# A change to a kernel

A Trainium2 kernel in raw Bass. Each change is traced through the code before it is run; then its result is given, and at the end why.

## The inputs

From the reference program:

~~~python
D_MODEL = 1024
BATCH = 1
SEQ = 1024
DEPTH = 1
RET_HEADS = 4
RET_HEAD_DIM = 128
RET_WIDTH = RET_HEADS * RET_HEAD_DIM
RET_CHUNK = 128
ROPE_BASE = 10000.0
SGU_GROUPS = 4
SGU_GROUP_DIM = 128
SGU_WIDTH = SGU_GROUPS * SGU_GROUP_DIM
SGU_CHUNK = 128
MIX_WIDTH = RET_WIDTH + SGU_WIDTH
PROJ_WIDTH = 4 * RET_WIDTH + 2 * SGU_WIDTH
D_FF = 2816
CONV_WIDTH = 3
EPS = 1e-6
_first_inputs = first_inputs
_narrow_inputs = first_inputs
D_MIX = D_MODEL
CONV_CH = D_MIX // 2
CONV_GROUPS = 8
N_HEADS = 8
HEAD_DIM = 64
ATT_CH = N_HEADS * HEAD_DIM
CONV_WIDTH_2 = 31
GRID_W = 64
MAX_KH = 8
KW = 16
PROJ_OUT = 3 * CONV_CH + 4 * ATT_CH
_first_inputs_2 = second_inputs
_narrow_inputs_2 = second_inputs
SB_HEADS = D_MODEL // (2 * HEAD_DIM)
SWA_HEADS = D_MODEL // (2 * HEAD_DIM)
SWA_KV_HEADS = max(1, SWA_HEADS // 4)
SB_WIDTH = SB_HEADS * HEAD_DIM
SWA_WIDTH = SWA_HEADS * HEAD_DIM
SWA_KV_WIDTH = SWA_KV_HEADS * HEAD_DIM
MIX_WIDTH_3 = SB_WIDTH + SWA_WIDTH
BLOCK = 128
def setup_inputs(seed=0):
    out = dict(first_inputs(seed))
    for name, value in second_inputs(seed + 1).items():
        if name != "x":
            out[name + "_2"] = value
    for name, value in third_inputs(seed + 2).items():
        if name != "x":
            out[name + "_3"] = value
    return out
def setup_inputs(seed=0):
    import zlib
    import numpy as np
    out = dict(_drawn_inputs(seed))
    spreads = {}
    factors = {}
    for name, (base, spread) in spreads.items():
        noise = np.random.default_rng([zlib.crc32(name.encode()), seed]).standard_normal(out[name].shape)
        drawn = base * np.exp(spread * noise) if base else spread * noise
        out[name] = __import__('jax').numpy.asarray(drawn.astype(out[name].dtype))
    for name, factor in factors.items():
        out[name] = (out[name] * factor).astype(out[name].dtype)
    return out
~~~

## The kernel

This version passes the check below. Parts that the changes do not touch are left out, as marked.

~~~python
from contextlib import ExitStack, contextmanager
import concourse.bass as bass
from concourse import mybir
import numpy as np
ALU = mybir.AluOpType
ACT = mybir.ActivationFunctionType
F32 = mybir.dt.float32
F32R = mybir.dt.float32r
BF16 = mybir.dt.bfloat16
AX_X = mybir.AxisListType.X
P = 128
S = 1024
# ... lines 13 to 15 left out
CH = 128
NCH = S // CH
# ... lines 18 to 21 left out
EPS = 1e-6
# ... lines 23 to 40 left out
BAND = 2 * CH
# ... lines 42 to 44 left out
    at = 0
# ... lines 46 to 56 left out
def shape_constants():
    f = np.float32
    i = np.arange(P)
    parts = [
# ... lines 61 to 70 left out
    at = 0
# ... lines 72 to 81 left out
    for h in range(RET_HEADS):
        lg = np.log(1.0 - 2.0 ** (-5.0 - h))
        diff = pos[None, :] - pos[:, None]
        scale = P ** -0.5
# ... lines 86 to 148 left out
    def to(self, name, *at):
        return self._tell(1, name, at)
    def landed(self, name, *at):
        return self._tell(16, name, at)
    def on(self, name, *at):
        value = self.values[(name, *at)] if self.values else 1
        return self.semaphore(name), value
# ... lines 156 to 158 left out
    def wait_ge(self, sem, value):
        if self.passed.get(sem.name, 0) < value:
            self.passed[sem.name] = value
            self.e.wait_ge(sem, value)
B1, MLP1, B2, B3, MLP3 = 0, 32, 98, 136, 162
N_TILES = 228
PAIRS = 4
def sb_tile(name, p):
    return B3 + 14 + p if name == "wq" else B3 + 2 + 3 * p + ("v", "k", "q").index(name)
# ... lines 168 to 177 left out
        first, step = {"a": (0, 2), "b": (1, 2), "z": (8, 1), "pw": (12, 1), "q": (14, 4), "v": (15, 4), "k": (16, 4),
                       "gate": (17, 4)}[name]
# ... lines 180 to 242 left out
class Memory:
    def __init__(self, nc, psum):
        self.nc, self.psum = nc, psum
        self.place = {}
        at = self.at
        self.x = at("residual", 16512, [P, KD, S])
        self.h_hi = at("h_hi", 56288, [P, KD, S], F32R)
        self.h_lo = at("h_lo", 89056, [P, KD, S], F32R)
# ... lines 251 to 255 left out
        Y, Z = 146400, 179168
# ... lines 257 to 311 left out
        W = Z + 12288
        self.sq = [at(f"sb_q{i}", W + 4096 * i, [P, S]) for i in range(2)]
        self.sk = [at(f"sb_k{i}", W + 16384 + 4096 * i, [P, S]) for i in range(2)]
        self.svtok = [at(f"sb_vtok{i}", W + 24576 + 4096 * i, [P, S]) for i in range(2)]
        self.left = [at(f"sb_left{i}", W + 32768 + 2080 * i, [P, HALF + 4]) for i in range(2)]
        self.square = at("attn_square", W + 12288, [P, HALF])
        self.kvt = at("kv_t", W + 28672, [P, S])
        self.svraw = self.y[:, 4, :]
        self.beta = [at(f"sb_beta{i}", o, [P, HALF])
                     for i, o in enumerate((Y + 5 * 4096, Y + 5 * 4096 + 2048, W + 8192, W + 10240))]
        self.n6_acc = self.y[:, 6, :]
        self.spt = [at(f"sb_pt{i}", Y + 7 * 4096 + 2048 * i, [P, HALF]) for i in range(2)]
        self.wbias = [at(f"swa_bias{i}", W + 16384 + 2048 * i, [P, 2, BAND]) for i in range(2)]
        self.wprob = [at(f"swa_p{i}", W + at_p, [P, 2, BAND]) for i, at_p in enumerate((24576, 26624, 20480))]
        self.wpt = [at(f"swa_pt{i}", W + 28672 + 2048 * i, [P, 2, 2, CH]) for i in range(2)]
        self.total = at("swa_total", W + 32768, [P, S])
        self.l1_last = at("l1_last", Z, [P, S])[:]
        self.eps_mean = at("eps_mean", 55232, [P, P])
        self.eps_square = at("eps_square", 55744, [P, 1])
        self.l3_acc = (at("l3_acc0", Z + 45056, [P, HALF])[:], self.c("mean512", HALF))
        self.unread = self.l3_acc[0]
# ... lines 333 to 336 left out
    def at(self, name, offset, shape, dt=F32):
        return self.nc.alloc_sbuf_tensor_at(name, shape, dt, offset=offset)
# ... lines 339 to 347 left out
    def block(self, buf, n):
        at = n % 2 * HALF
# ... lines 350 to 363 left out
        at = CONST_COLS[name]
        return self.common[:, at:at + n]
    def v(self, name, i=0):
        at = VEC[name] + i
        return self.vec[:, at:at + 1]
# ... lines 369 to 383 left out
        at, end = (NCH - 1 - qb) * CH, S
# ... lines 385 to 388 left out
STICK = stick_chunks()
STICK_DONE = [i for i, (qb, hh, _, _, _, last) in enumerate(STICK) if last and hh == 1 and qb % 4 == 3]
class TensorProgram:
    def __init__(self, nc, mem, s):
        self.q, self.pe, self.m, self.on, self.to = Queue(nc.tensor), nc.tensor, mem, s.on, s.to
# ... lines 394 to 400 left out
        self.m.place[made] = self.m.banks(first, n)
# ... lines 402 to 412 left out
    def gemm(self, out, n_k, w_hi, w_lo, at, src, steps={}):
# ... lines 414 to 427 left out
    def project_pair(self, h_hi, h_lo, emptied0, emptied1, between=None, parts=tuple(range(KD))):
        pe, t = self.pe, self.tile
        self.q.wait_ge(*self.on("w_lo", t))
        out = [self.acc(("proj", t), emptied0), self.acc(("proj", t + 1), emptied1)]
        together = KD - 3
        order = [(n, j) for j in range(2) for n in range(2)] + [(n, j) for n in range(2, together) for j in range(2)]
        order += [(n, j) for j in range(2) for n in range(together, KD)]
        for n, j in order:
            k = parts[n]
            if (n, j) == (2, 0) and between is not None:
                between()
            self.q.wait_ge(*self.on("w_lo", t + j))
            w_hi, w_lo = self.weights(t + j)
            for part, (w, low) in enumerate(((w_hi, 0), (w_lo, 0), (w_hi, 1))):
                if part == 0:
                    self.q.wait_ge(*self.on(*h_hi(k)))
                if part == 2:
                    self.q.wait_ge(*self.on(*h_lo(k)))
                for half, s in halves():
                    ins = pe.matmul(out[j][:, s], w[:, k, :], self.h(k, low)[:, s],
                                    start=(n == 0 and part == 0), stop=(n == KD - 1 and part == 2))
            if n == KD - 1:
                ins.then_inc(*self.to("proj", t + j))
        self.tile += 2
# ... lines 452 to 465 left out
    def project_pair_halves(self, h_hi, h_lo, emptied0, emptied1, steps):
# ... lines 467 to 471 left out
        for half, s in halves():
            for k, j in (first, second)[half]:
# ... lines 474 to 476 left out
                for part, (w, low) in enumerate(((w_hi, 0), (w_lo, 0), (w_hi, 1))):
                    if part == 0:
                        self.q.wait_ge(*self.on(*h_hi(k, half)))
                    if part == 2:
                        self.q.wait_ge(*self.on(*h_lo(k, half)))
# ... lines 482 to 523 left out
        pe, q, m, on, to = self.pe, self.q, self.m, self.on, self.to
# ... lines 525 to 528 left out
        at = REL_PAD
# ... lines 530 to 583 left out
    def gating(self):
        m, q, on, to = self.m, self.q, self.on, self.to
# ... lines 586 to 595 left out
        def mix(g):
# ... lines 597 to 599 left out
            for n in range(NCH):
                c = slice(n * CH, (n + 1) * CH)
# ... lines 602 to 608 left out
            self.project(("dve_u0", g), steps={3: lambda: mean(g), 6: lambda: variance(g)})
        turn(SGU_GROUPS - 1)
        mix(SGU_GROUPS - 1)
# ... lines 612 to 619 stand in the diff
        self.q.wait_ge(*self.on(*ready))
        self.column_mean("mean128", first, (f"pe_{name}_shift",), (f"dve_{name}_pre", KD - 1))
    def shifted_mean(self, name, acc):
# ... lines 623 to 626 left out
    def shifted_sums(self, name, total, last, squares):
# ... lines 628 to 653 left out
        m, q, on, name = self.m, self.q, self.on, plan.name
# ... lines 655 to 677 left out
        m, q, on, name, first = self.m, self.q, self.on, plan.name, plan.first["up", c]
# ... lines 679 to 749 left out
    def half_part(self, plan, g, side, n, k, out, half):
        m, block = self.m, plan.first["down", g] + 2 * side + n // 2
# ... lines 752 to 766 left out
    def second_part(self, plan, g, half, n, k, out):
        m, block = self.m, plan.first["down", g] + 2 * half + n // 2
# ... lines 769 to 775 left out
        m, q, on, to = self.m, self.q, self.on, self.to
# ... lines 777 to 786 left out
    def neighbourhood(self):
        m, q, on, to = self.m, self.q, self.on, self.to
# ... lines 789 to 803 left out
        rest = self.background([(t, 2 * ((t - B2) % 2), (evicted[MIXER2[t - B2][0]], MIXER2[t - B2][1]))
                                for t in range(first, last + 1)])
        self.run(rest, 12)
        for step in range(rows + 2):
# ... lines 808 to 876 left out
        at = (r % 8) * GRID_W
# ... lines 878 to 890 left out
        q, m, on, to = self.q, self.m, self.on, self.to
# ... lines 892 to 915 left out
        q, m, on, to = self.q, self.m, self.on, self.to
# ... lines 917 to 925 left out
    def background(self, jobs):
        for t, first_bank, emptied in jobs:
# ... lines 928 to 931 left out
            for k in range(KD):
                for part, (w, low) in enumerate(((w_hi, 0), (w_lo, 0), (w_hi, 1))):
                    for half, s in halves():
                        ins = self.pe.matmul(out[:, s], w[:, k, :], self.h(k, low)[:, s],
                                             start=(k == 0 and part == 0), stop=(k == KD - 1 and part == 2))
                        if k == KD - 1 and part == 2 and half == 1:
                            ins.then_inc(*self.to("proj", t))
# ... lines 939 to 945 stand in the diff
        for d in range(end):
            p, e = divmod(d, n_pairs)
            own, other = ((2, 0) if p % 2 == 0 else (0, 2))
            if e == 0:
                if p < PAIRS - 1:
                    t = sb_tile("v", p + 1)
                    rest = self.background([(t, own, ("act_svraw", p + 1)), (t + 1, other, ("act_sk", p + 1)),
                                            (t + 2, own, ("act_sq", p + 1))])
                else:
                    t = sb_tile("wq", 0)
                    rest = self.background([(t, 0, ("act_wq", 0)), (t + 1, 2, ("act_wq", 1))])
# ... lines 957 to 973 left out
        for _ in rest:
# ... lines 975 to 978 left out
        rest = self.background([(sb_tile("wq", 2), 2, ("act_wq", 2))])
        for step in range(2, PAIRS * NCH + OUT):
            if step < PAIRS * NCH:
                self.window_scores(step)
            if step == MEAN:
# ... lines 984 to 996 stand in the diff
        for _ in range(n):
            next(rest, None)
# ... lines 999 to 1001 left out
    def stick_scores(self, d):
        m, q, steps = self.m, self.q, (2 * d, 2 * d + 1)
        q.wait_ge(*self.on("act_sk", d // (len(STICK) // 2)))
        q.wait_ge(*self.on("act_sq", d // (len(STICK) // 2)))
        at = [divmod(step, len(STICK)) for step in steps]
        z = [self.take(("pe_sz", p, i), 4 + i % 2, 1, ("act_beta", p, i)) for p, i in at]
        for hh, (p, i) in enumerate(at):
# ... lines 1009 to 1012 left out
            if not first:
                ins.then_inc(*self.to("pe_sz", p, i))
        if first:
            for hh, (p, i) in enumerate(at):
                self.pe.matmul(z[hh][:, 0:CH], m.bar_b[:], m.turned_b[:], start=False, stop=True,
                               skip_group_check=True).then_inc(*self.to("pe_sz", p, i))
    def stick_turn(self, step):
        p, i = divmod(step, len(STICK))
        out = self.take(("pe_sturn", p, i), 6, 1, ("act_sturn", p, i))
        self.q.wait_ge(*self.on("dve_sprob", p, i))
        self.transposes(out, self.m.beta[i % 4], n=STICK[i][3] // CH).then_inc(*self.to("pe_sturn", p, i))
# ... lines 1024 to 1030 left out
        at = qb % 4 * CH
# ... lines 1032 to 1057 left out
    def window_out(self, step):
        p, n = divmod(step, NCH)
        m = self.m
        if n % 2 == 0:
            self.w_out = self.take(("pe_wout", p, n // 2), 7, 1, ("act_wout", p, n + 1))
        self.q.wait_ge(*self.on("act_v2"))
        self.q.wait_ge(*self.on("act_wturn", p, n))
        ks, at, g = range(2) if n else range(1, 2), n % 2 * CH, 64 * (p // 2)
        for kb in ks:
            for a in range(2):
                ins = self.pe.matmul(self.w_out[64 * a:64 * a + 64, at:at + CH], m.v2[:, n - 1 + kb, g:g + 64],
# ... lines 1069 to 1074 stand in the diff
    def __init__(self, nc, mem, s):
        self.q, self.act, self.m, self.on, self.to = Queue(nc.scalar), nc.scalar, mem, s.on, s.to
        self.next_split = 0
# ... lines 1078 to 1085 left out
    def rsqrt(self, src, out, eps, summed, told, loaded=False):
        if not loaded:
            self.act.preload_act_table_set("natural_log_exp_and_others")
        for half, s in halves():
            self.q.wait_ge(*self.on(*summed, half))
            self.act.activation(out[:, s], src[:, s], ACT.Ln, bias=self.m.c(f"eps{eps}", 1)).then_inc(
                *self.to(told[0] + "_ln", *told[1:], half))
            self.q.wait_ge(*self.on(told[0] + "_ln", *told[1:], half))
            self.act.activation(out[:, s], out[:, s], ACT.Exp, scale=-0.5).then_inc(*self.to(*told, half))
    def half_rsqrt(self, half, src, out, eps, summed, told):
# ... lines 1096 to 1099 left out
        self.act.activation(out, out, ACT.Exp, scale=-0.5).then_inc(*self.to(told, half))
    def half_square(self, n, half, index):
        m, s = self.m, slice(half * HALF, half * HALF + HALF)
        self.q.wait_ge(*self.on(f"dve_{n}_acc", index - 2))
        self.act.activation((m.n_buf0, m.n_buf1)[index % 2][:, s], m.x[:, index, s], ACT.Square).then_inc(
# ... lines 1105 to 1123 left out
    def first_norm(self):
        m, q, on, to = self.m, self.q, self.on, self.to
        q.wait_ge(*on("v_loaded"))
        self.split_up_to(0)
        for k in range(KD):
            q.wait_ge(*on(f"x{k}_loaded"))
            self.act.activation(m.h_hi[:, k, :], m.x[:, k, :], ACT.Copy, scale=m.v("mix_norm_g", k)).then_inc(*to("act_n1_hi", k))
# ... lines 1131 to 1139 left out
    def high_parts(self, norm, buf):
        for k in range(KD):
            self.q.wait_ge(*self.on(f"dve_{norm}_scaled", k))
            self.act.activation(self.m.h_hi[:, k, :], buf[k % len(buf)][:], ACT.Copy).then_inc(*self.to(f"act_{norm}_hi", k))
    def retention(self):
        act, q, m, on, to = self.act, self.q, self.m, self.on, self.to
        for h in range(RET_HEADS):
# ... lines 1147 to 1152 left out
            act.activation(m.rktok[:], m.place["pe_rkT", h], ACT.Copy,
                           scale=m.table[:, 2 * P:2 * P + 1]).then_inc(*to("act_rktok", h))
# ... lines 1155 to 1171 left out
    def gating(self):
        act, q, m, on, to = self.act, self.q, self.m, self.on, self.to
        def square(g):
# ... lines 1175 to 1220 left out
    def squares(self, n, index, tile, scale=None):
# ... lines 1222 to 1232 left out
        m, q, on = self.m, self.q, self.on
# ... lines 1234 to 1301 left out
        q, m, on, to, plan = self.q, self.m, self.on, self.to, PLAN1
# ... lines 1303 to 1332 left out
        q, m, on, to = self.q, self.m, self.on, self.to
# ... lines 1334 to 1384 left out
        m, q, on, name = self.m, self.q, self.on, plan.name
# ... lines 1386 to 1392 left out
        m, q, on, name = self.m, self.q, self.on, plan.name
# ... lines 1394 to 1402 left out
        m, q, on, name = self.m, self.q, self.on, plan.name
# ... lines 1404 to 1410 left out
        m, q, on, name = self.m, self.q, self.on, plan.name
# ... lines 1412 to 1424 left out
        act, q, m, on, to = self.act, self.q, self.m, self.on, self.to
# ... lines 1426 to 1441 left out
        m, q, on = self.m, self.q, self.on
# ... lines 1443 to 1459 left out
        act, q, m, on, to = self.act, self.q, self.m, self.on, self.to
# ... lines 1461 to 1473 left out
        for step in range(rows + 2):
# ... lines 1475 to 1615 left out
        act, q, m, on, to = self.act, self.q, self.m, self.on, self.to
# ... lines 1617 to 1636 left out
    def pointwise(self):
        act, q, m, on, to = self.act, self.q, self.m, self.on, self.to
# ... lines 1639 to 1642 left out
        def square(n):
# ... lines 1644 to 1648 left out
        def high(k):
            act.activation(m.h_hi[:, k, :], m.y[:, k, :], ACT.Copy).then_inc(*to("act_y_hi2", k))
# ... lines 1651 to 1671 left out
    def after_mix2(self):
        act, q, m, on, to = self.act, self.q, self.m, self.on, self.to
        def square(n, s=slice(0, S), told=()):
# ... lines 1675 to 1677 left out
            act.activation((m.n_buf0, m.n_buf1)[n % 2][:, s], m.x[:, n, s], ACT.Square, scale=LN_EPS ** 0.5).then_inc(
# ... lines 1679 to 1712 left out
    def shifted_rstd(self, name):
        m, q, on, to = self.m, self.q, self.on, self.to
        for half, s in halves():
# ... lines 1716 to 1718 left out
            self.act.activation(m.n_rstd[:, s], m.n_rstd[:, s], ACT.Exp, scale=-0.5).then_inc(*to(f"act_{name}_rstd", half))
# ... lines 1720 to 1725 left out
    def high_and_keep(self, name, bias, keep_scale, keep_bias):
        act, q, m, on, to = self.act, self.q, self.m, self.on, self.to
        for k in range(KD + 1):
            if k < KD:
                q.wait_ge(*on(f"dve_{name}_scaled", k))
                act.activation(m.h_hi[:, k, :], m.x[:, k, :], ACT.Identity, bias=m.v(bias, k)).then_inc(*to(f"act_{name}_hi", k))
# ... lines 1732 to 1736 left out
        act, q, m, on, to = self.act, self.q, self.m, self.on, self.to
# ... lines 1738 to 1762 left out
    def stick_keys(self, p):
        t = sb_tile("k", p)
        self.q.wait_ge(*self.on("proj", t))
        self.act.activation(self.m.sk[p % 2][:, ::-1], self.m.place["proj", t], ACT.Copy).then_inc(*self.to("act_sk", p))
    def queries(self, name, p):
        t = sb_tile(name, p)
        self.q.wait_ge(*self.on("proj", t))
# ... lines 1770 to 1776 stand in the diff
        for d in range(end):
            p, e = divmod(d, n_pairs)
# ... lines 1779 to 1782 left out
            if p < PAIRS - 1:
                t = sb_tile("v", p + 1)
# ... lines 1785 to 1798 left out
                self.split_up_to(sb_tile("wq", 2))
# ... lines 1800 to 1804 left out
        q.wait_ge(*on("pe_sz", PAIRS - 1, len(STICK) - 1))
        self.queries("wq", 1)
        self.split_up_to(sb_tile("wq", 3))
        for step in range(2, PAIRS * NCH + OUT):
            if step < PAIRS * NCH:
                self.window_exp(step)
            if step < PAIRS * NCH + TURN:
# ... lines 1812 to 1830 stand in the diff
        m, n, z = self.m, STICK[i][3], self.m.place["pe_sz", p, i]
        self.q.wait_ge(*self.on("pe_sz", p, i))
        self.q.wait_ge(*self.on("dve_scol", p, i))
        self.act.activation(m.left[i % 2][:, 1:n + 1], z[:, 0:n], ACT.Sigmoid, scale=-1.0).then_inc(*self.to("act_gamma", p, i))
        if step >= 4:
            self.q.wait_ge(*self.on("pe_sturn", *divmod(step - 4, len(STICK))))
        self.act.activation(m.beta[i % 4][:, 0:n], z[:, 0:n], ACT.Sigmoid).then_inc(*self.to("act_beta", p, i))
    def stick_turn(self, step):
        p, i = divmod(step, len(STICK))
        n = STICK[i][3]
# ... lines 1841 to 1853 left out
    def window_turn(self, step):
# ... lines 1855 to 1858 left out
        if step >= 2:
            self.q.wait_ge(*self.on("pe_wout", *divmod(step - 2, NCH)))
        self.act.activation(self.m.wpt[n % 2][:, first:, :, :], src[:, first:, :, :], ACT.Copy).then_inc(*self.to("act_wturn", p, n))
    def window_out(self, step):
        p, n = divmod(step, NCH)
        if n % 2 == 0:
            return
        self.q.wait_ge(*self.on("pe_wout", p, n))
        self.act.activation(self.m.y[:, p + 4, (n - 1) * CH:(n + 1) * CH], self.m.place["pe_wout", p, n // 2][:, 0:BAND],
# ... lines 1868 to 1874 stand in the diff
    def after_mix3(self):
        m, q, on = self.m, self.q, self.on
        at = VEC["ln1_b_3"]
        q.wait_ge(*on("dve_y_lo3", KD - 1))
        self.act.activation(m.l2_bias[:], m.vec[:, at:at + KD], ACT.Copy, scale=ALPHA).then_inc(*self.to("act_l2_bias"))
# ... lines 1880 to 1894 left out
        act, q, m, on, to, plan = self.act, self.q, self.m, self.on, self.to, PLAN3
# ... lines 1896 to 1951 left out
        m, q, on, name = self.m, self.q, self.on, plan.name
# ... lines 1953 to 1986 left out
        q, m, on, name = self.q, self.m, self.on, plan.name
# ... lines 1988 to 1993 left out
    def last_norm(self):
        act, q, m, on, to = self.act, self.q, self.m, self.on, self.to
        act.preload_act_table_set("natural_log_exp_and_others")
        def square(k, half):
            q.wait_ge(*on("dve_down", PLAN3.d[2 * NGROUP - 2 + k // 4], k % 4, half))
            act.activation(m.l3_sq[half][k], m.x[:, k, half * HALF:half * HALF + HALF], ACT.Square).then_inc(*to("act_l3_sq", k, half))
        def rstd(half):
# ... lines 2001 to 2004 left out
            act.activation(var, var, ACT.Exp, scale=-0.5).then_inc(*to("act_l3_rstd", half))
# ... lines 2006 to 2025 left out
class VectorProgram:
    def __init__(self, nc, mem, s):
        self.q, self.dve, self.m, self.on, self.to = Queue(nc.vector), nc.vector, mem, s.on, s.to
# ... lines 2029 to 2039 left out
    def scale(self, dst, src, gain, rstd, told, ready=None):
        cuts = [(0, S)] if ready is None else [(0, HALF), (HALF, S)]
        for half, (lo, hi) in enumerate(cuts):
            s = slice(lo, hi)
            if ready is not None:
                self.q.wait_ge(*self.on(ready, half))
            ins = self.dve.scalar_tensor_tensor(dst[:, s], src[:, s], gain, rstd[:, s], ALU.mult, ALU.mult)
        ins.then_inc(*self.to(*told))
    def low(self, k, src, hi, high, told):
        self.q.wait_ge(*self.on(high, k))
        self.dve.tensor_tensor(self.m.h_lo[:, k, :], src, hi.bitcast(F32), ALU.subtract).then_inc(*self.to(told, k))
# ... lines 2051 to 2068 left out
        m, q, on, to = self.m, self.q, self.on, self.to
# ... lines 2070 to 2097 left out
        dve, q, m, on, to = self.dve, self.q, self.m, self.on, self.to
# ... lines 2099 to 2113 left out
        dve, q, m, on, to = self.dve, self.q, self.m, self.on, self.to
# ... lines 2115 to 2182 left out
        self.dve.tensor_tensor(dst[:], self.m.place["proj", t], self.m.n1_rstd, ALU.mult).then_inc(*self.to(*told))
# ... lines 2184 to 2187 left out
        dve, q, m, on, to = self.dve, self.q, self.m, self.on, self.to
# ... lines 2189 to 2206 left out
        def v(g):
            self.times_rstd(m.sv[g % 2], 16 + 2 * g, ("dve_sv", g))
# ... lines 2209 to 2228 left out
        def low(k):
            self.low(k, m.y[:, k, :], m.h_hi[:, k, :], "act_y_hi1", "dve_y_lo1")
# ... lines 2231 to 2249 left out
        self.dve.scalar_tensor_tensor(x, x, alpha, self.m.place["proj", t], ALU.mult, ALU.add).then_inc(
            *self.to("dve_mix" + block, n))
# ... lines 2252 to 2255 left out
        self.dve.scalar_tensor_tensor(x, x, alpha, self.m.place["proj", t][:, s], ALU.mult, ALU.add).then_inc(
            *self.to("dve_mix" + block, n, *upto(half)))
# ... lines 2258 to 2279 left out
        def low(k, half):
            s = slice(half * HALF, half * HALF + HALF)
            self.q.wait_ge(*self.on("act_n2_hi", k, half))
            self.dve.tensor_tensor(m.h_lo[:, k, s], m.normed[k][:, s], m.h_hi[:, k, s].bitcast(F32), ALU.subtract).then_inc(
                *self.to("dve_n2_lo", k, half))
# ... lines 2285 to 2307 left out
        dve, to, (t1, t2, t3) = self.dve, self.to, (self.m.t_source(PLAN1, k, i) for i in range(3))
# ... lines 2309 to 2417 left out
        m, dve, on, to = self.m, self.dve, self.on, self.to
# ... lines 2419 to 2473 left out
        m, dve, to = self.m, self.dve, self.to
# ... lines 2475 to 2483 left out
        def low(k, half):
            s = slice(half * HALF, half * HALF + HALF)
            self.q.wait_ge(*self.on("act_n4_hi", k, half))
            dve.tensor_tensor(m.h_lo[:, k, s], (m.m_buf0, m.m_buf1)[k % 2][:, s], m.h_hi[:, k, s].bitcast(F32),
                              ALU.subtract).then_inc(*to("dve_n4_lo", k, half))
# ... lines 2489 to 2495 left out
        dve, q, m, on, to = self.dve, self.q, self.m, self.on, self.to
        at = VEC["b_in_2"] + 12
# ... lines 2498 to 2511 left out
        for step in range(PAIRS * ROWS):
# ... lines 2513 to 2571 left out
        self.dve.scalar_tensor_tensor(u, m.place["proj", t], m.v("b_in_2", i), u, ALU.add, ALU.mult).then_inc(*self.to("dve_u", i))
# ... lines 2573 to 2612 left out
        q, m, on = self.q, self.m, self.on
# ... lines 2614 to 2617 left out
        def low(k):
            q.wait_ge(*on("act_c_hi", k))
            self.dve.tensor_tensor(m.c_lo[k], m.y[:, k, :], m.c_hi[k].bitcast(F32), ALU.subtract).then_inc(*self.to("dve_c_lo", k))
# ... lines 2621 to 2628 left out
        dve, q, m, on, to = self.dve, self.q, self.m, self.on, self.to
# ... lines 2630 to 2637 left out
        def low(k):
            self.low(k, m.y[:, k, :], m.h_hi[:, k, :], "act_y_hi2", "dve_y_lo2")
# ... lines 2640 to 2653 left out
    def after_mix2(self):
        dve, q, m, on, to = self.dve, self.q, self.m, self.on, self.to
        shift = ("pe_l1_shift",)
        added = []
        def add_square(buf, ready, told, first=None):
            q.wait_ge(*on(*ready))
            if added:
                self.after(*added[-1])
            dve.tensor_tensor(m.n_acc[:], m.n_acc[:] if first is None else first[:], buf[:], ALU.add).then_inc(*to(*told))
            added.append(told)
        def shifted(n):
            q.wait_ge(*on("act_n5_sq", n))
            x = m.x[:, n, :]
            dve.scalar_tensor_tensor(x, x, m.v("final_g_2", n), m.place[shift], ALU.mult, ALU.subtract).then_inc(*to("dve_l1_shift", n))
# ... lines 2668 to 2678 left out
        dve.tensor_tensor(m.x[:, 0, :], m.m_acc[:], m.place[shift], ALU.subtract).then_inc(*to("dve_l1_shift", 0))
# ... lines 2680 to 2690 left out
        dve.scalar_tensor_tensor(m.l1_last, m.x[:, last, :], m.v("final_g_2", last), m.place[shift], ALU.mult,
                                 ALU.subtract).then_inc(*to("dve_l1_pre", last))
# ... lines 2693 to 2695 left out
        dve.scalar_tensor_tensor(m.l1_last, m.place["proj", B2 + 30 + last], m.v("final_g_2", last), m.l1_last, ALU.mult,
                                 ALU.add).then_inc(*to("dve_l1_shift", last))
# ... lines 2698 to 2708 left out
    def shifted_norm(self, name, mean, last, eps, gain, bias, t):
        dve, q, m, on, to = self.dve, self.q, self.m, self.on, self.to
        total = m.place[(f"pe_{name}_var",)]
        def centre(k):
            x = m.x[:, k, :]
            dve.tensor_tensor(x, last if k == KD - 1 else x, mean[:], ALU.subtract).then_inc(*to(f"dve_{name}_cent", k))
# ... lines 2715 to 2718 left out
        def low(k):
            q.wait_ge(*on(f"act_{name}_hi", k))
            dve.scalar_tensor_tensor(m.h_lo[:, k, :], m.x[:, k, :], m.v(bias, k), m.h_hi[:, k, :].bitcast(F32), ALU.add,
                                     ALU.subtract).then_inc(*to(f"dve_{name}_lo", k))
# ... lines 2723 to 2725 left out
        for half, s in halves():
            q.wait_ge(*on(f"act_{name}_msq", half))
            q.wait_ge(*on(f"pe_{name}_var", half))
            dve.scalar_tensor_tensor(m.n_rstd[:, s], total[:, s], eps, m.m_rstd[:, s], ALU.add, ALU.subtract).then_inc(
# ... lines 2730 to 2738 left out
    def attention(self):
        OUT, NORM = 4, 1
        dve, q, m, on, to = self.dve, self.q, self.m, self.on, self.to
# ... lines 2742 to 2749 left out
        for d in range(end):
# ... lines 2751 to 2764 left out
            elif e == 7:
                self.split_up_to(sb_tile("wq", 2))
        q.wait_ge(*on("sinks_loaded"))
        for step in range(PAIRS * NCH + OUT):
            if step < PAIRS * NCH:
                self.window_max(step)
            if 0 <= step - NORM < PAIRS * NCH:
                self.window_probabilities(step - NORM)
# ... lines 2773 to 2796 stand in the diff
        if step >= 2:
            self.after("dve_sprob", *divmod(step - 2, len(STICK)))
# ... lines 2799 to 2803 left out
    def stick_weights(self, step):
        p, i = divmod(step, len(STICK))
        n = STICK[i][3]
        dve, q, m, on, to = self.dve, self.q, self.m, self.on, self.to
# ... lines 2808 to 2814 left out
        dve.tensor_tensor(beta[:, 0:n], beta[:, 0:n], left[:, 0:n], ALU.mult).then_inc(*to("dve_sprob", p, i))
# ... lines 2816 to 2833 left out
    def add_square(self, total, tile, first, squared, told, before):
        dve, m = self.dve, self.m
        if first:
            dve.tensor_tensor(total, tile, tile, ALU.mult).then_inc(*self.to(*told))
            return
        self.after(*before)
        if self.squared:
            self.after(*self.squared)
        self.squared = told
        square = m.square[:, 0:tile.shape[-1]]
        dve.tensor_tensor(square, tile, tile, ALU.mult).then_inc(*self.to(*squared))
        self.after(*squared)
        dve.tensor_tensor(total, total, square, ALU.add).then_inc(*self.to(*told))
    def window_max(self, step):
        p, n = divmod(step, NCH)
        dve, q, m, on, to = self.dve, self.q, self.m, self.on, self.to
# ... lines 2850 to 2854 left out
        if step >= 3:
            q.wait_ge(*on("pe_wturn", *divmod(step - 3, NCH)))
# ... lines 2857 to 2863 left out
        dve.tensor_tensor(st[:, 2, :], sink, st[:, 0, :], ALU.subtract).then_inc(*to("dve_wd", p, n))
    def window_probabilities(self, step):
        p, n = divmod(step, NCH)
        dve, q, m, on, to = self.dve, self.q, self.m, self.on, self.to
# ... lines 2868 to 2870 left out
        self.after("dve_wsum", p, n)
        dve.reciprocal(st[:, 5, :], st[:, 5, :]).then_inc(*to("dve_wrec", p, n))
        self.after("dve_wrec", p, n)
# ... lines 2874 to 2887 stand in the diff
        for k in range(5):
            if 2 <= k < 4:
                self.after("dve_y_lo3", k + 2)
            if k < 4:
                self.scale(bufs[k % 2], m.y[:, k + 4, :], m.v("swa_norm_g_3", k), m.y[:, 0, :], ("dve_n7_scaled", k),
                           "act_n7_rstd" if k == 0 else None)
            if k:
                self.low(k + 3, bufs[(k - 1) % 2], m.h_hi[:, k + 3, :], "act_y_hi3", "dve_y_lo3")
    def after_mix3(self):
        dve, q, m, on, to = self.dve, self.q, self.m, self.on, self.to
# ... lines 2898 to 2900 left out
        def ahead(n):
            x = m.x[:, n, :]
            dve.scalar_tensor_tensor(x, x, ALPHA, m.place[shift], ALU.mult, ALU.subtract).then_inc(*to("dve_l2_pre", n))
        def add_square(n, first, told):
            q.wait_ge(*on("act_l2_sq", n))
            if n > 1:
                self.after("dve_l2_uacc", n - 1)
            dve.tensor_tensor(m.m_acc[:], first[:], (m.n_buf0, m.n_buf1)[n % 2][:], ALU.add).then_inc(*to(*told))
# ... lines 2909 to 2913 left out
        for n in range(2):
            x = m.x[:, n, :]
            self.after("dve_mix3", n)
            dve.tensor_tensor(x, x, m.place[shift], ALU.subtract).then_inc(*to("dve_l2_shift", n))
# ... lines 2918 to 2921 left out
            dve.tensor_tensor(x, x, m.place["proj", B3 + 18 + n], ALU.add).then_inc(*to("dve_l2_shift", n))
# ... lines 2923 to 2942 left out
    def centre(self, *tiles):
        if tiles:
            self.q.wait_ge(*self.on("pe_l3_mean", 1))
        for n in tiles:
            x = self.m.x[:, n, :]
            self.dve.tensor_tensor(x, x, self.m.place[("pe_l3_mean",)], ALU.subtract).then_inc(*self.to("dve_l3_cent", n))
# ... lines 2949 to 2953 left out
    def mlp3(self):
        dve, q, m, on, to, plan = self.dve, self.q, self.m, self.on, self.to, PLAN3
        def sums(k):
# ... lines 2957 to 2961 left out
            dve.tensor_tensor(t1, x1[:, HALF:S], x1[:, 0:HALF], ALU.subtract).then_inc(*to("dve_t_summlp3", k, 0))
            self.after("dve_t_summlp3", k, 0)
            dve.tensor_tensor(t2, x2[:, HALF:S], t1, ALU.subtract).then_inc(*to("dve_t_summlp3", k, 1))
            dve.tensor_tensor(t3, x2[:, HALF:S], x1[:, HALF:S], ALU.subtract).then_inc(*to("dve_t_summlp3", k, 2))
# ... lines 2966 to 2972 left out
            dve.tensor_tensor(m.tp[:], m.ta[:], m.place["proj", plan.b[c]], ALU.mult).then_inc(*to("dve_mmlp3", c))
# ... lines 2974 to 2987 left out
        for k in range(4):
            t4 = m.t_source(plan, k, 3)
            self.after("dve_t_lomlp3", k, 1)
            dve.tensor_tensor(t4, m.x[:, k + 4, 0:HALF], t4, ALU.subtract).then_inc(*to("dve_t_summlp3", k, 3))
# ... lines 2992 to 3038 left out
        dve, q, m, on, to, name = self.dve, self.q, self.m, self.on, self.to, plan.name
# ... lines 3040 to 3048 left out
        q, m, on, name, c = self.q, self.m, self.on, plan.name, LAST
# ... lines 3050 to 3066 left out
    def block_sums(self, plan, n):
# ... lines 3068 to 3072 left out
        if j == plan.S3:
            q.wait_ge(*on(f"w_loaded{plan.a[i] % 2}", plan.a[i]))
            q.wait_ge(*on(f"w_loaded{plan.b[i] % 2}", plan.b[i]))
            dve.tensor_tensor(u[:, 0:HALF], g[:, 0:HALF], u[:, 0:HALF], ALU.subtract).then_inc(*to("dve_wsum" + name, i, plan.S3))
        elif j == plan.S2:
# ... lines 3078 to 3082 left out
            dve.tensor_tensor(m.wsum, u[:, HALF:S], u[:, 0:HALF], ALU.subtract).then_inc(*to("dve_wsum" + name, i, plan.S2))
        elif j == plan.S1:
# ... lines 3085 to 3088 left out
            dve.tensor_tensor(m.wsum, g[:, HALF:S], m.wsum, ALU.subtract).then_inc(*to("dve_wsum" + name, i, plan.S4))
# ... lines 3090 to 3106 left out
    def last_norm(self):
# ... lines 3108 to 3125 left out
            add(k, 1)
        for done in L3_BETWEEN[4]:
            scaled(done, 0)
# ... lines 3129 to 3137 stand in the diff
            for k in range(1, KD):
# ... lines 3139 to 3144 stand in the diff
                self.q.wait_ge(*(self.on("pool_l3_acc", k - 1, half) if k > 1 else self.on("act_l3_sq", 0, half)))
                self.q.wait_ge(*self.on("act_l3_sq", k, half))
                self.pool.tensor_tensor(total, total, self.m.l3_sq[half][k], ALU.add).then_inc(*self.to("pool_l3_acc", k, half))
class SyncProgram:
# ... lines 3149 to 3242 left out
    def sliding_window(self):
# ... lines 3244 to 3246 left out
        q.wait_ge(*on("pe_sz", PAIRS - 2, len(STICK) - 1))
        for p in range(PAIRS):
            if p == 2:
                self.load_up_to(B3 + 19)
            if p >= 2:
                q.wait_ge(*on("dve_wmax", p - 2, NCH - 1))
# ... lines 3253 to 3349 left out
~~~

## The check

Each version is built for the chip and then run in the instruction-level simulator with its race detector on. The run must end, and the outputs must be finite and agree with the reference within bounds. A version can fail by a data race, a semaphore race, a deadlock, NaN or inf, wrong values, a read of memory that it has not written, or a refusal by the build. The simulator fills memory that was never written with NaN and refuses most reads of bytes that still belong to an earlier tile.

## Change 1, to the kernel above

~~~diff
--- before.py
+++ after.py
@@ -612,8 +612,9 @@
     def mix_out(self, block, between=None, parts=tuple(range(KD)), steps={}, later=None):
         add = "dve_mix" + block
         self.n_acc = 0
-        self.project_pair(lambda k: ("act_y_hi" + block, k), lambda k: ("dve_y_lo" + block, k), (add, 0), (add, 1),
-                          between, parts)
+        first_half = "pool_y_lo3" if block == "3" else "dve_y_lo" + block
+        self.project_pair(lambda k: ("act_y_hi" + block, k), lambda k: (first_half if k < 4 else "dve_y_lo" + block, k),
+                          (add, 0), (add, 1), between, parts)
         for n in range(2, KD):
             self.project((later or add, n), steps=steps.get(n, {}))
     def shift(self, name, first, *ready):
@@ -939,7 +940,7 @@
                             self.tile = t + 1
                         yield
     def attention(self):
-        TURN, OUT, VTOK, MEAN = 2, 3, 5, 12
+        TURN, OUT, VTOK, MEAN, WQ3 = 2, 3, 5, 18, 10
         m, n_pairs = self.m, len(STICK) // 2
         end = PAIRS * n_pairs
         self.q.wait_ge(*self.on("dve_sb_consts"))
@@ -984,13 +985,12 @@
                 self.q.wait_ge(*self.on("dve_sacc", PAIRS - 1, STICK_DONE[-1]))
                 out = self.take(("pe_n6_mean",), 2, 2, ("act_n6_rstd", 1))
                 self.means(out, "mean512", m.n6_acc, "pe_n6_mean")
+            elif step == WQ3:
                 rest = self.background([(sb_tile("wq", 3), 2, ("act_wq", 3))])
-            elif step >= 3 and step != MEAN + 1:
-                self.run(rest, 3)
+            self.run(rest, 4)
             if TURN <= step < PAIRS * NCH + TURN:
                 self.window_turn(step - TURN)
-            if step >= 3 and step not in (MEAN, MEAN + 1):
-                self.run(rest, 3)
+            self.run(rest, 4)
             if step >= OUT:
                 self.window_out(step - OUT)
     def run(self, rest, n):
@@ -1069,6 +1069,8 @@
                                      m.wpt[n % 2][:, kb, a, :], start=(kb == ks[0]), stop=(kb == 1))
         ins.then_inc(*self.to("pe_wout", p, n))
     def window_mean(self):
+        for n in range(1, NCH - 2, 2):
+            self.q.wait_ge(*self.on("pool_wtotal", PAIRS - 1, n))
         self.q.wait_ge(*self.on("dve_wtotal", PAIRS - 1, NCH - 1))
         self.column_mean("mean512", self.m.total, ("pe_n7_mean",), ("act_n7_rstd", 1))
 class ScalarProgram:
@@ -1770,7 +1772,7 @@
         self.act.activation(self.m.sq[p % 2][:], self.m.place["proj", t], ACT.Copy, scale=SCALE).then_inc(
             *self.to("act_s" + name if name == "q" else "act_wq", p))
     def attention(self):
-        TURN, OUT, MEAN = 2, 3, 12
+        TURN, OUT = 2, 3
         act, q, m, on = self.act, self.q, self.m, self.on
         n_pairs = len(STICK) // 2
         end = PAIRS * n_pairs
@@ -1812,19 +1814,19 @@
                 self.window_turn(step - TURN)
             if step >= OUT:
                 self.window_out(step - OUT)
-            if step == 11:
+            if step == 9:
                 q.wait_ge(*on("pe_wscore", 0, NCH - 1))
                 self.queries("wq", 2)
                 self.split_up_to(B3 + 18)
-            elif step == MEAN:
-                self.rsqrt(m.place[("pe_n6_mean",)], m.y[:, 7, :], EPS, ("pe_n6_mean",), ("act_n6_rstd",))
-            elif step == 22:
+            elif step == 17:
                 q.wait_ge(*on("pe_wscore", 1, NCH - 1))
                 self.queries("wq", 3)
                 self.split_up_to(B3 + 19)
-            elif 23 <= step < 27:
-                k = step - 23
-                q.wait_ge(*on("dve_n6_scaled", k))
+            elif step == 19:
+                self.rsqrt(m.place[("pe_n6_mean",)], m.y[:, 7, :], EPS, ("pe_n6_mean",), ("act_n6_rstd",), loaded=True)
+            elif step in N6_HIGH:
+                k = N6_HIGH.index(step)
+                q.wait_ge(*on("pool_n6_scaled", k))
                 act.activation(m.h_hi[:, k, :], m.y[:, k, :], ACT.Copy).then_inc(*self.to("act_y_hi3", k))
     def stick_sigmoids(self, step):
         p, i = divmod(step, len(STICK))
@@ -1868,7 +1870,9 @@
                             ACT.Copy).then_inc(*self.to("act_wout", p, n))
     def window_norm(self):
         act, q, m, on, to = self.act, self.q, self.m, self.on, self.to
-        self.rsqrt(m.place[("pe_n7_mean",)], m.y[:, 0, :], EPS, ("pe_n7_mean",), ("act_n7_rstd",))
+        for k in range(4):
+            q.wait_ge(*on("pool_y_lo3", k))
+        self.rsqrt(m.place[("pe_n7_mean",)], m.y[:, 0, :], EPS, ("pe_n7_mean",), ("act_n7_rstd",), loaded=True)
         for k in range(4):
             q.wait_ge(*on("dve_n7_scaled", k))
             act.activation(m.h_hi[:, k + 4, :], m.y[:, 1 + k % 2, :], ACT.Copy).then_inc(*to("act_y_hi3", k + 4))
@@ -2773,24 +2777,14 @@
             if step == 3:
                 self.stick_done(2 * end - 1)
                 self.stick_squares(2 * end - 1)
-            if step >= OUT:
-                self.window_squares(step - OUT)
+            if step == PAIRS * NCH + OUT - 1:
+                self.last_squares()
             if step == 4:
                 self.split_up_to(sb_tile("wq", 3))
-            elif step == 11:
+            elif step == 10:
                 self.split_up_to(B3 + 18)
-            elif step == 22:
+            elif step == 18:
                 self.split_up_to(B3 + 19)
-            if 23 <= step < 27:
-                k = step - 23
-                y = m.y[:, k, :]
-                if k == 0:
-                    q.wait_ge(*on("act_n6_rstd", 1))
-                    q.wait_ge(*on("proj", sb_tile("wq", 3)))
-                self.scale(y, y, m.v("sb_norm_g_3", k), m.y[:, 7, :], ("dve_n6_scaled", k))
-            if 24 <= step < 28:
-                k = step - 24
-                self.low(k, m.y[:, k, :], m.h_hi[:, k, :], "act_y_hi3", "dve_y_lo3")
     def stick_carry(self, step):
         p, i = divmod(step, len(STICK))
         left, first = self.m.left[i % 2], STICK[i][4]
@@ -2874,14 +2868,13 @@
         for a in range(2):
             ins = dve.tensor_scalar(pr[:, a, lo:], pr[:, a, lo:], st[:, 5, a:a + 1], None, ALU.mult)
         ins.then_inc(*to("dve_wprob", p, n))
-    def window_squares(self, step):
-        p, n = divmod(step, NCH)
-        if n % 2 == 0:
-            return
+    def last_squares(self):
+        p, n = PAIRS - 1, NCH - 1
         m, s = self.m, slice((n - 1) * CH, (n + 1) * CH)
         self.q.wait_ge(*self.on("act_wout", p, n))
-        self.add_square(m.total[:, s], m.y[:, p + 4, s], p == 0, ("dve_wsquare", p, n), ("dve_wtotal", p, n),
-                        ("dve_wtotal", p - 1, n))
+        self.q.wait_ge(*self.on("pool_wtotal", p, n - 2))
+        self.add_square(m.total[:, s], m.y[:, p + 4, s], False, ("dve_wsquare", p, n), ("dve_wtotal", p, n),
+                        ("pool_wtotal", p - 1, n))
     def window_norm(self):
         m = self.m
         bufs = (m.y[:, 1, :], m.y[:, 2, :])
@@ -3129,9 +3122,46 @@
         for k in range(KD):
             scaled(k, 1)
 L3_CENTRED = {(MEAN_IN, 2): (0, 1), (MEAN_IN, 3): (2, 3), (MEAN_IN, 4): (4,), (MEAN_IN + 1, 2): (5,), (MEAN_IN + 1, 3): (6, 7)}
+N6_HIGH = (22, 25, 28, 31)
 class PoolProgram:
     def __init__(self, nc, mem, s):
         self.q, self.pool, self.m, self.on, self.to = Queue(nc.gpsimd), nc.gpsimd, mem, s.on, s.to
+    def window_squares(self, p, n):
+        m, q, s = self.m, self.q, slice((n - 1) * CH, (n + 1) * CH)
+        y, square = m.y[:, p + 4, s], m.square[:, 0:BAND]
+        q.wait_ge(*self.on("act_wout", p, n))
+        if p == 0:
+            self.pool.tensor_tensor(m.total[:, s], y, y, ALU.mult).then_inc(*self.to("pool_wtotal", p, n))
+            return
+        if (p, n) == (1, 1):
+            q.wait_ge(*self.on("dve_sacc", PAIRS - 1, STICK_DONE[-1]))
+        else:
+            q.wait_ge(*(self.on("pool_wtotal", p, n - 2) if n > 1 else self.on("pool_wtotal", p - 1, NCH - 1)))
+        self.pool.tensor_tensor(square, y, y, ALU.mult).then_inc(*self.to("pool_wsquare", p, n))
+        q.wait_ge(*self.on("pool_wsquare", p, n))
+        self.pool.tensor_tensor(m.total[:, s], m.total[:, s], square, ALU.add).then_inc(*self.to("pool_wtotal", p, n))
+    def window(self):
+        m, q, on, to = self.m, self.q, self.on, self.to
+        q.wait_ge(*on("pe_sz", PAIRS - 1, len(STICK) - 1))
+        q.wait_ge(*on("dve_sprob", PAIRS - 1, len(STICK) - 1))
+        for step in range(PAIRS * NCH):
+            p, n = divmod(step, NCH)
+            if n % 2 and step < PAIRS * NCH - 1:
+                self.window_squares(p, n)
+            if step + 4 in N6_HIGH:
+                k = N6_HIGH.index(step + 4)
+                y = m.y[:, k, :]
+                q.wait_ge(*on("act_n6_rstd", 1))
+                self.pool.tensor_tensor(y, y, m.y[:, 7, :], ALU.mult).then_inc(*to("pool_n6_normed", k))
+                q.wait_ge(*on("pool_n6_normed", k))
+                self.pool.tensor_scalar(y, y, m.v("sb_norm_g_3", k), None, ALU.mult).then_inc(*to("pool_n6_scaled", k))
+            if step + 3 in N6_HIGH:
+                self.low(N6_HIGH.index(step + 3))
+    def low(self, k):
+        m = self.m
+        self.q.wait_ge(*self.on("act_y_hi3", k))
+        self.pool.tensor_tensor(m.h_lo[:, k, :], m.y[:, k, :], m.h_hi[:, k, :].bitcast(F32), ALU.subtract).then_inc(
+            *self.to("pool_y_lo3", k))
     def program(self):
         for half, s in halves():
             total = self.m.n_acc[:, s]
@@ -3139,6 +3169,7 @@
                 self.q.wait_ge(*(self.on("pool_n3_acc", k - 1, half) if k > 1 else self.on("act_n3_sq", 0, half)))
                 self.q.wait_ge(*self.on("act_n3_sq", k, half))
                 self.pool.tensor_tensor(total, total, self.m.n3_square(k, half), ALU.add).then_inc(*self.to("pool_n3_acc", k, half))
+        self.window()
         for half in range(2):
             total = self.m.l3_sq[half][0]
             for k in range(1, KD - 2):
~~~

### Trace

1. The diff, in order.
 - Tensor `mix_out`: for block "3" the low-part wait for k<4 becomes `pool_y_lo3`.
 - Tensor `attention`: MEAN 12→18, WQ3=10, and `run(rest, 4)` twice per step. This touches the PSUM taken at bank 2 (wq2, wq3, `pe_n6_mean`).
 - Tensor `window_mean`: new waits on `pool_wtotal`(3, 1/3/5).
 - Scalar `attention`: wq2 at step 9, wq3 at 17, rsqrt into `m.y[:, 7, :]` at 19, and h_hi writes at steps 22, 25, 28, 31.
 - Scalar `window_norm`: waits on `pool_y_lo3`, with `loaded=True`.
 - Vector: squares, n6 scale and lows removed; `last_squares` at step 35; splits at 10 and 18.
 - Pool: new `window` with squares, n6 scale and lows on `m.total`, `m.square`, y0..y7 and h_lo. `program` calls it between the n3 and l3 sums.

2. Does the PE finish wq2 before `rest` is replaced at step 10? The `yield` sits inside the half loop, so one tile gives 8·3·2 = 48 yields. Steps 2 to 9 give 8 per step, 64 in all, so wq2 ends at step 7. wq3 runs over steps 10 to 15. The count closes.

3. Bank 2 order: wq2 is emptied by `act_wq` 2 (Scalar step 9), wq3 by `act_wq` 3 (Scalar step 17), and the mean is taken at PE step 18. Scalar step 9 needs PE work of step 9 at most: exp 9, turn 7, out 6. Step 17 needs PE step 17 at most. Neither waits on the PE step that waits for it, so there is no cycle. `self.queries("wq", 2)` overwrites sq[0] after `pe_wscore`(0,7), and wq3 overwrites sq[1] after `pe_wscore`(1,7). Closed.

4. The removed Vector block held `q.wait_ge(*on("proj", sb_tile("wq", 3)))`, which kept h_hi/h_lo from being overwritten while wq3 still read them. Is that cover lost? `queries` on Scalar waits for `proj` of wq3 at step 17, before any h_hi write at step 22 or later. Pool's low waits for `act_y_hi3`, which follows. The cover survives.

5. Splits: B3+18 reuses the buffers of B3+16, whose projection ends at PE step 7; B3+19 reuses those of B3+17, ended at PE step 15. The split bodies are left out, but the new places (9/10 and 17/18) lie after those projections. No fault is shown here.

6. Pool `window` and its memory. `m.total` (W+32768) lies over `left`, and `window` first waits for the last `dve_sprob`, issued by the multiply that reads `left`. `m.square` is reused between Pool instructions, and `pool_wsquare` and the previous `pool_wtotal` are waited for each time. The Trainium skill's GPSIMD page says consecutive Pool instructions are no barrier between cores; here the waits are present as well. All operands are SBUF, so the no-PSUM rule holds.

7. Pool timing against Scalar, as a deadlock question. `if step + 4 in N6_HIGH` scales k=0..3 at Pool steps 18, 21, 24, 27. `step + 3` makes the lows at 19, 22, 25, 28. Squares at odd Pool step s wait for `act_wout` of index s, which Scalar issues at its step s+3.
 - k=0 follows squares 17 (Scalar step 20) and is awaited at Scalar step 22.
 - k=1 follows squares 21 (Scalar 24) and is awaited at 25.
 - k=2 follows squares 23 (Scalar 26) and is awaited at 28.
 - k=3 follows squares 27 (Scalar 30) and is awaited at 31.
 - The lows 0, 1, 2 wait for Scalar 22, 25, 28, and each comes before the next scale's deadline.
 No cycle appears.

8. What do the scales read? `self.pool.tensor_tensor(y, y, m.y[:, 7, :], ALU.mult)` reads all 1024 columns of y7, the n6 rstd written at Scalar step 19. Who else writes y7? Scalar `window_out` writes `m.y[:, p + 4, (n - 1) * CH:(n + 1) * CH]`. For p=3 that is y7.
 The first such write is (3,1), index 25, at Scalar step 28, columns 0:256. The next is (3,3), index 27, at Scalar step 30, columns 256:512.

9. Are all four reads of y7 finished before Scalar step 28 writes it? In that step `self.window_out(step - OUT)` precedes the if/elif chain, so `q.wait_ge(*on("pool_n6_scaled", k))` for k=2 comes after the write. The latest Pool signal Scalar has taken by then is `pool_n6_scaled` 1, at step 25. `window_out` itself waits only for `pe_wout`(3,1).
 Could that wait carry Pool's k=2 read indirectly? The added PE waits on Pool are in `window_mean` and `mix_out`, after the window loop. Vector's wait on Pool is in `last_squares` at step 35. Neither reaches `pe_wout`(3,1). So Pool's k=2 read of y7 and Scalar's write of y7[0:256] are unordered.

10. Does the old schedule explain the difference? It scaled k=0..3 at Vector steps 23..26, and Scalar waited for them at steps 23..26, all before the step-28 write. Spreading N6_HIGH to 28 and 31 moved two reads past that safe point.

11. The k=3 read: at Pool step 25 `window_squares(3, 1)` waits for `act_wout`(3,1), and at step 27 `window_squares(3, 3)` waits for `act_wout`(3,3) before the k=3 scale. This read is therefore ordered, but after columns 0:512 of y7 have become attention output. Channel block 3 is multiplied by the wrong numbers on every schedule. The write (3,5), at Scalar step 32, comes after the wait at 31, so it adds no further race.

12. Is y6 hit the same way? n6_acc is y6, read by the PE mean at step 18. Scalar waits for `pe_n6_mean` at 19 and first writes y6 for (2,1) at step 20. That one closes.

13. Remaining places. `last_squares` waits for `act_wout`(3,7) and `pool_wtotal`(3,5), and Pool skips step 31, so the square buffer changes hands in order. `window_mean` waits for Pool's three totals and Vector's last. Scalar `window_norm` waits for all `pool_y_lo3` before writing y0, and the y1 and y2 buffers follow from that. Whether the Exp/Ln table set is already active for `loaded=True` rests on lines 1800 to 1804, left out.

14. Weighing: the k=2 read of y7 against the step-28 write lacks any ordering, whatever the timing, and comes before the k=3 misread can reach an output. The race detector should meet it first; wrong values would be the result without it. The forecast is a data race on y7 between Pool's scale and Scalar's window output.

Verdict before the run: it fails with a data race (chance of passing: 4 in 100).

### Result

The version failed with a data race.

~~~text
RaceCondition: Single-core race (core 0)
WRITE(y_57) without proper synchronization with prior op READ(y_57) which is Pool instruction #47, but this WRITE is only synchronized with Pool instructions through #43.
Prior Instruction I-25376 :  PL TensorTensor out=[dt.float32@y_57_set+2048:[[8192, 128], [1, 1024]]] in=[dt.float32@y_57_set+2048:[[8192, 128], [1, 1024]], dt.float32@y_57_set+7168:[[8192, 128], [1, 1024]]] op=AluOpType.mult  update:S[pool_norm_normed]++1
Current Instruction I-17946 : ACT Activation wait:S[pe_wout]>=26 out=[dt.float32@y_57_set+7168:[[8192, 128], [1, 256]]] in=[dt.float32@psum_set+3584:[[4096, 128], [1, 256]], 0, 1, 0] func=ActivationFunctionType.Copy  update:S[act_wout]++1
~~~

## Trying a fix

Steps 9 and 11 found it: Pool #47 is the k=2 read of y7 (`y_57_set+7168`), while Scalar's 256-column write knows Pool only through #43. All four scales must be awaited before Scalar step 28. `N6_HIGH` sets both engines' places, so its late entries are the fault.

~~~diff
--- before.py
+++ after.py
@@ -3123,5 +3123,5 @@
             scaled(k, 1)
 L3_CENTRED = {(MEAN_IN, 2): (0, 1), (MEAN_IN, 3): (2, 3), (MEAN_IN, 4): (4,), (MEAN_IN + 1, 2): (5,), (MEAN_IN + 1, 3): (6, 7)}
-N6_HIGH = (22, 25, 28, 31)
+N6_HIGH = (21, 23, 25, 27)
 class PoolProgram:
     def __init__(self, nc, mem, s):
~~~

Scalar takes the last `pool_n6_scaled` at step 27, before step 28 writes y7. Pool scales at steps 17, 19, 21 and 23; the squares before them need Scalar steps 20, 22, 24 and 26, each one step ahead of the matching wait. Lows wait for 21, 23, 25 and 27, so no cycle arises. High parts still follow step 17's projection wait. A fault in left-out lines, such as the table behind `loaded=True`, remains the main risk. Chance of passing: 88 in 100.

The patched version passed the check.

The run bears out that y7 was reused too early: with only `N6_HIGH` changed, the check passes. The patched version was not run on a chip. The patch cures the fault, since Scalar takes all four scale signals before step 28. It gives up the three-step spacing and the last entry at 31. A buffer for the rstd outside y7 could keep both, if a free range exists.

## Why change 1 failed

A write by one engine must be synchronized with every earlier read of the same bytes by another engine, as the race detector's message puts it for this pair. Before the change, program order gave this: Scalar waited for each Vector scale at steps 23 to 26, ahead of its first copy into y7. A chip would compute wrong values too: engines are unsynchronized per the Trainium skill's overview, and the failing version makes k=3 read overwritten columns on every schedule.

The trace in hindsight. Step 9 decided it. Step 6 is too wide in saying "`pool_wsquare` and the previous `pool_wtotal` are waited for each time". At (1,1) the code waits for `dve_sacc` in place of `pool_wtotal`. Step 11's k=3 misread follows from the code, but no run shows it alone; the patched version lacks it, since that read now comes at Pool step 23, before y7 is overwritten. Steps 5 and 13 rested partly on left-out lines, for the splits and the table set. The passing run reports no fault in either.

To carry over. When a change moves reads of a shared buffer to later steps or to another engine, find the first step at which any other use overwrites that buffer, and check that the write is ordered after every remaining read, by the writer's own wait or through a chain of other engines' signals.
